# A change to a kernel

A Trainium2 kernel in raw Bass. Each change is traced through the code before it is run; then its result is given, and at the end why.

## The inputs

From the reference program:

~~~python
D_MODEL = 2048
BATCH = 1
SEQ = 256
DEPTH = 1
MIX_WIDTH = D_MODEL
HEAD_DIM = 128
ATTN_WIDTH = MIX_WIDTH // 2
ATTN_HEADS = ATTN_WIDTH // HEAD_DIM
POOL_WIDTH = MIX_WIDTH - ATTN_WIDTH
POOL_WINDOWS = (2, 4, 8, 16)
POOL_GROUPS = len(POOL_WINDOWS)
POOL_GROUP_WIDTH = POOL_WIDTH // POOL_GROUPS
IN_WIDTH = 3 * ATTN_WIDTH + POOL_WIDTH
MOBA_BLOCK = 256
MOBA_TOPK = 3
Q_CHUNK = 64
REL_BUCKETS = 32
REL_MAX_DIST = 1024
D_FF = 256 * ((8 * D_MODEL // 3 + 255) // 256)
CONV_WIDTH = 3
EPS = 1e-6
NEG = -1e30
DEPTH_2 = 2
N_META = 16
GRID_W = 64
EPS_2 = 1e-5
N_EVEN = (DEPTH_2 + 1) // 2
N_ODD = DEPTH_2 // 2
SSD_HEAD_DIM = 64
SSD_WIDTH = D_MODEL
SSD_HEADS = SSD_WIDTH // SSD_HEAD_DIM
SSD_GROUPS = 8
SSD_STATE = 128
SSD_GN = SSD_GROUPS * SSD_STATE
SSD_CONV = 5
SSD_CONV_CH = SSD_WIDTH + 2 * SSD_GN
CHUNK = 128
CONV_WIDTH_2 = D_MODEL
CONV_KERNEL = 31
IN_E = sum(IN_E_SIZES)
OUT_E = SSD_WIDTH + CONV_WIDTH_2
NA_HEAD_DIM = 64
NA_WIDTH = D_MODEL
NA_KH = 8
NA_KW = 16
def setup_inputs(seed=0):
    out = dict(first_inputs(seed))
    for name, value in second_inputs(seed + 1).items():
        if name != "x":
            out[name + "_2"] = value
    return out
def setup_inputs(seed=0):
    import zlib
    import numpy as np
    out = dict(_drawn_inputs(seed))
    spreads = {}
    factors = {'attn_norm_g': 3.832,
     'q_norm_g': 8.0,
     'k_norm_g': 8.0,
     'ffn_norm_g': 3.633,
     'conv_b': 7.642,
     'e_norm_g_2': 3.909,
     'e_conv_b_2': 3.938,
     'e_ssd_norm_g_2': 6.029,
     'e_dw_b_2': 8.0,
     'e_ln_g_2': 8.0,
     'e_ln_b_2': 8.0,
     'o_norm_g_2': 8.0,
     'o_rpb_2': 8.0,
     'final_norm_g_2': 22.183,
     'e_D_2': 64.0}
    for name, (base, spread) in spreads.items():
        noise = np.random.default_rng([zlib.crc32(name.encode()), seed]).standard_normal(out[name].shape)
        drawn = base * np.exp(spread * noise) if base else spread * noise
        out[name] = __import__('jax').numpy.asarray(drawn.astype(out[name].dtype))
    for name, factor in factors.items():
        out[name] = (out[name] * factor).astype(out[name].dtype)
    return out
~~~

## The kernel

This version passes the check below. Parts that the changes do not touch are left out, as marked.

~~~python
from contextlib import ExitStack
import concourse.bass as bass
import numpy as np
from concourse import mybir
P = 128
D = 2048
KT = D // P
META = 16
SEQ = 256
TOK = META + SEQ
HEADS = 8
FF = 5632
FT = FF // P
RING = 4
CW = 8 * P
LEAD = 3
# ... lines 17 to 19 left out
TAPS = 31
# ... lines 21 to 27 left out
ADD, SUB, MUL, MAX = ALU.add, ALU.subtract, ALU.mult, ALU.max
# ... lines 29 to 50 left out
DW = (432, 656)
YSEGS = (((0, 0, 272), (P, 272, 144), (2 * P, 416, 16)), ((0, 0, 128), (0, 128, 256), (0, 384, 272)))
def program(nc, io):
    ctx = ExitStack()
    with ctx:
        base = 16512
        arena = [base]
        def at(name, cols, dtype=F32, offset=None):
            size = 2 if dtype == BF16 else 4
            shape, n = [P, cols], cols * size
            if offset is None:
                offset = arena[0]
                arena[0] += -(-n // 32) * 32
            return nc.alloc_sbuf_tensor_at(name, shape, dtype, offset=offset)
        raw = [at(f"raw{s}", CW) for s in range(RING)]
        whi = [at(f"whi{s}", CW, F32R) for s in range(RING)]
        wlo = [at(f"wlo{s}", CW, F32R) for s in range(RING)]
# ... lines 68 to 70 left out
        Y = arena[0]
# ... lines 72 to 84 left out
        U = arena[0]
# ... lines 86 to 110 left out
        yah = at("yah", KT * TOK, F32R, Y)
        yal = at("yal", KT * TOK, F32R, Y + 17408)
        cx = at("cx", 32 * TOK, F32, Y + 34816)
        zb = at("zb", KT * TOK, F32, Y + 34816)
        uc = at("uc", KT * TOK, F32, Y + 52224)
        ybh = at("ybh", KT * TOK, F32R, Y + 52224)
        ybl = at("ybl", KT * TOK, F32R, Y + 34816)
        w = Y + 69632
# ... lines 119 to 127 left out
        dtr = at("dtr", 3 * 64, F32, U + 1088)
        acsr = at("acsr", 3 * 64, F32, U + 1088 + 768)
        xr = [at(f"xr{n}", 3 * SEQ, F32, w + n * 3072) for n in range(2)]
        cbm = [at(f"cbm{n}", DW[n], F32, w + 6144 + n * 1728) for n in range(2)]
# ... lines 132 to 146 stand in the diff
        mean = at("mean", TOK, F32, w + 7744)
        lacc = at("lacc", TOK, F32, w + 8832)
        lrs = at("lrs", TOK, F32, w + 9920)
        ars = at("ars", TOK, F32, w + 11008)
        lt = at("lt", TOK, F32, w + 12096)
        le = at("le", TOK, F32, w + 13184)
        yt = at("yt", TOK, F32, w + 14272)
        lsq = at("lsq", 2 * TOK, F32, w + 15360)
        oh = at("oh", KT * SEQ, F32R, Y)
        ol = at("ol", KT * SEQ, F32R, Y + 16384)
        n0 = Y + 34816
# ... lines 158 to 168 left out
        nez = at("nez", SEQ, F32, n0 + 18240)
        no = at("no", SEQ, F32, n0 + 19264)
        result = at("result", KT * SEQ, F32, n0 + 20480)
        brows = nc.dram_tensor("bias_rows", (P, HEADS * 384), F32, kind="Internal").ap()
# ... lines 173 to 178 stand in the diff
                sems[name] = ctx.enter_context(nc.semaphore(name))
            return sems[name]
        for s_ in range(RING):
            sem(f"raw_in{s_}")
        def chunk(phase, i, j):
            return i * PHASES[phase][1] + (first(phase, 1) + j)
        def turn(phase, i, j):
            return i * (PHASES[phase][1] // RING) + (first(phase, 1) + j) // RING
# ... lines 187 to 190 left out
        def wait_chunk_done(eng, phase, i, j):
            eng.wait_ge(sem("chunk_done"), chunk(phase, i, j) + (1 + RING))
        def wait_lo(eng, phase, i, j):
            eng.wait_ge(sem("lo_done"), chunk(phase, i, j) + (1 + RING))
        class Chain:
# ... lines 196 to 198 left out
            def begin(self, i=0, per=0, start=0):
                self.i, self.per, self.start, self.k = i, per, start, 0
            def mark(self, ins):
                ins.then_inc(self.sem, 1)
                self.k += 1
            def wait(self, back=0):
                n = self.base + self.k - back
                if self.per:
                    n = self.i * self.per + (n - self.start * self.per)
                self.eng.wait_ge(self.sem, n)
            def link(self, ins):
                self.mark(ins)
                self.wait()
            def end(self, n=1):
                assert self.per in (0, self.k), f"{self.k} steps, not {self.per}"
                self.base += n * self.k
                self.begin()
        def tok(t, k, i, per, off, n, wide=TOK):
            if isinstance(i, int):
                o = (per * i + k) * wide + off
                return t[:, o:o + n]
            return t[:, bass.ds(i * (per * wide) + (k * wide + off), n)]
# ... lines 221 to 225 left out
        def ncol(t, k, i, per, rows=P):
# ... lines 227 to 232 left out
        def _(sp):
# ... lines 234 to 236 left out
            sp.dma_start(raw[0][:, :], io["w_qkvp"][0][:, 0:CW]).then_inc(sem("raw_in0"), 16)
            sp.dma_start(x[:, half:2 * half], io["x_tok"][:, half:2 * half]).then_inc(sem("x_in2"), 16)
            def load(phase, i, j, weights, tiles, k, off, width):
                s = j % RING
                sp.wait_ge(sem("lo_done"), chunk(phase, i, j) + 1)
                n = i * tiles + k
                src = weights[n] if isinstance(n, int) else \
                    weights[bass.ds(n, 1), :, :].rearrange("a p n -> p (a n)")
                sp.dma_start(raw[s][:, 0:width], src[:, off:off + width]).then_inc(sem(f"raw_in{s}"), 16)
# ... lines 246 to 278 left out
            def rpb_row(n):
                src = bass.AP(tensor=io["rpb"].tensor, offset=(4 + n) * P,
                              ap=[[15 * P, 2 * NPAIR], [0, 64], [1, P]])
                sp.dma_start(nrows[:, n].rearrange("h (q n) -> h q n", q=64),
                             src).then_inc(sem("nrows_out"), 16)
# ... lines 284 to 299 left out
            with sp.Fori(0, NPAIR) as i:
                for j in range(4):
                    load("na", i, j, io["w_na"], 4, j // 2, (j % 2) * CW, CW)
                sp.wait_ge(sem("chunk_done"), chunk("na", 0, 0) + RING)
                sp.wait_ge(sem("btr_free"), i * 2 + 2)
                for h in range(2):
                    for half in range(2):
                        rows = nrows[bass.ds(i * 2 + h, 1), 1 - half:7 - half, 63:63 + 64 * (P - 1)]
                        rows = rows.rearrange("a r (q n) -> q (a r) n", n=P - 1)[:, :, 0:64]
                        sp.dma_start(btr[64 * half:64 * half + 64, 384 * h:384 * h + 384].rearrange(
                            "q (r n) -> q r n", r=6), rows).then_inc(sem("btr_in"), 16)
# ... lines 311 to 313 left out
            for n in range(4):
                sp.wait_ge(sem("result_ready"), 4 * (n + 1))
                o = slice(n * 4 * SEQ, (n + 1) * 4 * SEQ)
# ... lines 317 to 319 left out
        def _(pool):
            pool.sem_inc(sem("btr_free"), 2)
            def decay_rows(g, v, dst):
                k, d = divmod(v, 2)
# ... lines 324 to 358 stand in the diff
                for h in range(2):
                    o = slice(384 * h, 384 * h + 384)
                    ins = nc.gpsimd.tensor_tensor(btm[:, o], btr[:, o], cmask[:, :], ADD)
                    ins.then_inc(sem("btr_free"), 1)
        @block.scalar
        def _(act):
# ... lines 365 to 372 left out
            def split(phase, i, j, lead=LEAD):
                s = (j + lead) % RING
                act.wait_ge(sem(f"raw_in{s}"), turn(phase, i, j + lead) * 16 + 16)
                act.wait_ge(sem("chunk_done"), chunk(phase, i, j) + (lead + 1))
                A.copy(whi[s][:, :], raw[s][:, :]).then_inc(sem("hi_done"), 1)
            def evacuated(phase, i, k):
                act.wait_ge(sem("bank_free"), tile(phase, i, k) + 3)
            def square(src, k, n):
                act.wait_ge(sem("acc_done"), n + 1)
                A.activation(sq[:, k * TOK:k * TOK + TOK], src, ACT.Square).then_inc(sem("sq_done"), 1)
# ... lines 383 to 386 left out
            def gate(out, src, func, ready, scale=1.0):
                A.activation(out, src, func, scale=scale).then_inc(sem(ready), 1)
# ... lines 389 to 411 left out
            for j in range(LEAD):
# ... lines 413 to 421 left out
                A.copy(whi[j][:, :], raw[j][:, :]).then_inc(sem("hi_done"), 1)
# ... lines 423 to 484 left out
            A.activation(ea[0:64, 0:1], vcol("a_log", rows=64), ACT.Exp)
            A.activation(dtb[0:64, :], dta[0:64, :], ACT.Exp, scale=-1.0).then_inc(sem("dt_exp"), 1)
            def xbc(i, before):
                split("xbc", i, 0)
                if before:
                    act.wait_ge(sem("c5_ready"), i * 2)
                    gate(tok(cx, -1, i, 2, 0, TOK), c5[1][:, :], ACT.Silu, "cx_ready")
                split("xbc", i, 1)
                split("xbc", i, 2)
                act.wait_ge(sem("c5_ready"), i * 2 + 1)
                gate(tok(cx, 0, i, 2, 0, TOK), c5[0][:, :], ACT.Silu, "cx_ready")
                split("xbc", i, 3)
            table(SILU)
            xbc(0, False)
            with act.Fori(1, 16) as i:
                xbc(i, True)
# ... lines 501 to 507 stand in the diff
                    act.wait_ge(sem("y_done"), i * 4 + (v + 1))
                    for h in range(2):
                        for n, ((rows, o, w_), (t0, _, _)) in enumerate(zip(SEGS[1], YSEGS[1])):
                            ins = A.activation(eb[0:rows, h * DW[1] + o:h * DW[1] + o + w_],
                                               rows_of[v][0:rows, h * TOK + t0:h * TOK + t0 + w_],
                                               ACT.Relu, scale=-1.0,
                                               bias=ncol(acsr, n * 64 + 32 + 2 * k + h, i, 4, rows))
                    ins.then_inc(sem("folded"), 1)
# ... lines 516 to 522 stand in the diff
                             scale=(1.0, -1.0)[d]).then_inc(sem("e_done"), 1)
            def zexp(i, k):
                evacuated("ssd", i, k)
# ... lines 526 to 549 stand in the diff
                    split("glu", i, j)
# ... lines 551 to 565 stand in the diff
            for j in range(4):
                split("outa", 0, j)
            with act.Fori(0, 8) as i:
                for k in range(2):
                    act.wait_ge(sem("ln_diff"), i * 2 + (k + 1))
                    act.wait_ge(sem("ln_acc"), i * 2 + (k + 1))
                    A.activation(lsq[:, k * TOK:k * TOK + TOK], tok(uc, k, i, 2, 0, TOK),
                                 ACT.Square).then_inc(sem("ln_sq"), 1)
            norm(4)
            ch.end()
            def outa(i, splits):
                for j in range(4):
                    if splits:
                        split("outa", i, j)
                    if j in (0, 2):
                        act.wait_ge(sem("lt_ready"), i * 2 + (j // 2 + 1))
                        gate(le[:, :], lt[:, :], ACT.Silu, "le_ready")
# ... lines 583 to 627 left out
        def _(pe):
            T = nc.tensor
            pe.sem_inc(sem("chunk_done"), RING)
# ... lines 631 to 645 left out
            def stream_x(phase, i, j, off=0, n=TOK):
                product(phase, i, j, j // 2, xh, xl, ktiles(j), TOK, off, n, j % 2 == 0, j % 2 == 1)
# ... lines 648 to 722 left out
            stream_x("up", 0, 0, META, SEQ)
            pe.wait_ge(sem("xs_ready"), 16 + 16)
            stream_x("up", 0, 1, META, SEQ)
            pe.wait_ge(sem("acc_done"), 2 + 32)
            norm(1)
            stream_x("up", 0, 2, META, SEQ)
            stream_x("up", 0, 3, META, SEQ)
            with pe.Fori(1, 44) as i:
                for j in range(4):
                    stream_x("up", i, j, META, SEQ)
            with pe.Fori(0, 8) as i:
# ... lines 734 to 736 left out
                    product("down", i, j, j // 6, fh, fl, kts, SEQ, 0, SEQ, j % 6 == 0, j % 6 == 5)
            for j in range(4):
                pe.wait_ge(sem("xs_ready"), 32 + 4 * (j + 1))
                if j == 3:
# ... lines 741 to 749 stand in the diff
                            ident[0:64, 0:64])
# ... lines 751 to 756 stand in the diff
                T.matmul(bank[6][:, 0:TOK], bg[:, 0:P], c_all, start=True, stop=True)
                T.matmul(bank[7][:, 0:TOK], bg[:, P:2 * P], c_all, start=True, stop=True)
                T.matmul(bank[5][0:16, 0:TOK], bg[:, 2 * P:TOK], c_all, start=True, stop=True
                         ).then_inc(sem("cb_done"), 1)
                for k in range(2):
                    for n in range(2):
                        T.transpose(bank[4][:, n * SEQ + k * P:n * SEQ + k * P + P],
# ... lines 764 to 797 stand in the diff
            pe.wait_ge(sem("acc_done"), 2 + 64)
            norm(3)
            pe.wait_ge(sem("ya_ready"), 16)
# ... lines 801 to 807 stand in the diff
                            j % 2 == 1)
            outa(0)
            pe.wait_ge(sem("ln_acc"), 2 + 16)
            T.matmul(bank[2][:, 0:TOK], ones[:, :], lacc[:, :], start=True,
                     stop=True).then_inc(sem("ss_done"), 1)
            with pe.Fori(1, 8) as i:
                outa(i)
            with pe.Fori(0, 8) as i:
# ... lines 816 to 887 left out
        def _(dve):
            V = nc.vector
            ch = Chain(dve, "vector_steps")
            dve.sem_inc(sem("lo_done"), RING)
            dve.sem_inc(sem("bank_free"), 2)
            dve.sem_inc(sem("acc_done"), 2)
            dve.sem_inc(sem("ln_acc"), 2)
            dve.sem_inc(sem("btm_free"), 1)
            def split(phase, i, j, lead=LEAD):
                s = (j + lead) % RING
                dve.wait_ge(sem("hi_done"), chunk(phase, i, j) + (lead + 1))
                V.tensor_tensor(wlo[s][:, :], raw[s][:, :], whi[s][:, :].bitcast(F32),
                                SUB).then_inc(sem("lo_done"), 1)
# ... lines 901 to 907 left out
            def both(src, hi_, lo_, gain):
                ch.link(V.tensor_scalar(hi_, src, gain, None, MUL))
                return V.scalar_tensor_tensor(out=lo_, in0=src, scalar=gain, in1=hi_.bitcast(F32),
                                              op0=MUL, op1=SUB)
# ... lines 912 to 914 left out
            def add_square(k, n):
                dve.wait_ge(sem("sq_done"), n + 1)
                dve.wait_ge(sem("acc_done"), n + 2)
                V.tensor_tensor(acc[:, :], acc[:, :], sq[:, k * TOK:k * TOK + TOK],
                                ADD).then_inc(sem("acc_done"), 1)
# ... lines 920 to 924 left out
            def norm(n, out, e, src=None, temp=acc):
                dve.wait_ge(sem("ss_done"), n + 1)
                V.tensor_scalar(nv[:, :], bank[2][:, 0:TOK], 1.0 / D, e, MUL,
                                ADD).then_inc(sem("nv_ready"), 1)
# ... lines 929 to 934 left out
            for half in range(2):
                dve.wait_ge(sem(("x_in", "x_in2")[half]), 16)
                with dve.Fori(4 * half, 4 * half + 4) as i:
                    for k in range(2):
                        dve.wait_ge(sem("xh_ready"), i * 2 + (k + 1))
                        V.scalar_tensor_tensor(out=tok(xl, k, i, 2, 0, TOK), in0=tok(x, k, i, 2, 0, TOK),
                                               scalar=vcol("g_attn", k, i, 2),
                                               in1=tok(xh, k, i, 2, 0, TOK).bitcast(F32),
                                               op0=MUL, op1=SUB).then_inc(sem("xs_ready"), 1)
                        add_square(k, i * 2 + k)
                for s in ((0,), (1, 2))[half]:
                    dve.wait_ge(sem("hi_done"), s + 1)
                    V.tensor_tensor(wlo[s][:, :], raw[s][:, :], whi[s][:, :].bitcast(F32),
                                    SUB).then_inc(sem("lo_done"), 1)
# ... lines 949 to 981 left out
            def qkv(i, attn):
# ... lines 983 to 998 left out
                V.tensor_scalar(vq[:, :], bank[2][:, :], 1.0 / P, EPS1, MUL,
                                ADD).then_inc(sem("vq_ready"), 1)
# ... lines 1001 to 1028 left out
            def mix(g, src, shift):
                w_ = 2 << g
                for k in range(2):
# ... lines 1032 to 1035 left out
                    ins = V.scalar_tensor_tensor(out=praw[:, m:m + SEQ], in0=src[:, t:t + SEQ],
# ... lines 1037 to 1048 left out
            for n in range(8):
                dve.wait_ge(sem("pool_mm"), n + 1)
                src, o = pbank("pool", n)[:, 0:SEQ], slice((8 + n) * SEQ, (9 + n) * SEQ)
                gain = vcol("pool_scale", n)
                ch.link(V.tensor_scalar(fh[:, o], src, gain, None, MUL))
                V.scalar_tensor_tensor(out=fl[:, o], in0=src, scalar=gain, in1=fh[:, o].bitcast(F32),
                                       op0=MUL, op1=SUB).then_inc(sem("bank_free"), 1)
            dve.wait_ge(sem("bank_free"), tile("pool", 0, 7) + 3)
            for n in range(8):
                dve.sem_inc(sem("y_ready"), 1)
# ... lines 1059 to 1100 left out
            with dve.Fori(0, 44) as i:
# ... lines 1102 to 1112 left out
                both_of(cg[:, :], tok(fh, 0, i, 1, 0, SEQ, SEQ),
                        tok(fl, 0, i, 1, 0, SEQ, SEQ)).then_inc(sem("f_ready"), 1)
# ... lines 1115 to 1141 left out
            V.tensor_tensor(acs[32:64, :], dta[32:64, :], acs[32:64, :],
                            SUB).then_inc(sem("acs_ready"), 1)
            for n in range(2):
                ch.mark(V.memset(pad5[n][:, 0:2], 0.0))
                ch.link(V.memset(pad5[n][:, TOK + 2:TOK + 4], 0.0))
            ch.end()
            def conv5(i, k):
                split("xbc", i, 2 * k)
                split("xbc", i, 2 * k + 1)
                scaled("xbc", i, 2 * k + 1, k, pad5[k][:, 2:TOK + 2], rs[0])
                def c(n):
                    return vcol("conv5", 6 * k + n, i, 12)
                if not isinstance(i, int):
                    dve.wait_ge(sem("cx_ready"), i * 2 + (k - 1))
                ch.link(V.tensor_scalar(c5[k][:, :], pad5[k][:, 0:TOK], c(0), c(5), MUL, ADD))
                for n in range(1, 5):
                    ins = V.scalar_tensor_tensor(out=c5[k][:, :], in0=pad5[k][:, n:n + TOK],
                                                 scalar=c(n), in1=c5[k][:, :], op0=MUL, op1=ADD)
# ... lines 1160 to 1198 stand in the diff
                    for n, ((rows, o, w_), (t0, _, _)) in enumerate(zip(SEGS[d], YSEGS[d])):
                        m0 = 0 if d == 0 else (3 - n) * P
                        ins = V.tensor_tensor(cbm[d][0:rows, o:o + w_],
                                              bank[(6, 7, 5)[n]][0:rows, t0:t0 + w_],
                                              tri[0:rows, m0:m0 + w_], MUL)
                ch.link(ins)
            def turned(i):
                dve.wait_ge(sem("y_done"), i * 4 + 2)
                for d in range(2):
                    dt_ = dtr[:, 96 * d + 12 * i:96 * d + 12 * i + 12] if isinstance(i, int) else \
                        dtr[:, bass.ds(i * 12 + 96 * d, 12)]
                    dt_ = dt_.rearrange("p (h n) -> p n h", n=3)
                    for k in range(2):
                        V.tensor_tensor(
                            xr[d][0:16, 2 * SEQ + k * P:2 * SEQ + k * P + P].rearrange("p (h c) -> p h c", h=2),
                            bank[6 + k][0:16, TOK:TOK + P].rearrange("p (h c) -> p h c", h=2),
                            dt_[0:16, 2, 2 * k:2 * k + 2].unsqueeze(2).to_broadcast([16, 2, 64]), MUL)
                    V.tensor_tensor(
                        xr[d][:, 0:2 * SEQ].rearrange("p (n h c) -> p n h c", n=2, h=4),
# ... lines 1218 to 1292 stand in the diff
                                                  MUL, ADD)
                        elif n == 1:
# ... lines 1295 to 1319 stand in the diff
            ch.end()
            for j in range(1, 4):
                split("outa", 0, j)
            with dve.Fori(0, 8) as i:
                for k in range(2):
                    uct = tok(uc, k, i, 2, 0, TOK)
                    V.tensor_tensor(uct, uct, mean[:, :], SUB).then_inc(sem("ln_diff"), 1)
                for k in range(2):
                    dve.wait_ge(sem("ln_sq"), i * 2 + (k + 1))
                    dve.wait_ge(sem("ln_acc"), i * 2 + (k + 2))
                    V.tensor_tensor(lacc[:, :], lacc[:, :], lsq[:, k * TOK:k * TOK + TOK],
                                    ADD).then_inc(sem("ln_acc"), 1)
            norm(4, lrs, EPS2)
            ch.end()
            def outa(i, splits):
                for k in range(2):
                    if splits:
                        split("outa", i, 2 * k)
                    uct, zbt = tok(uc, k, i, 2, 0, TOK), tok(zb, k, i, 2, 0, TOK)
                    ch.link(V.scalar_tensor_tensor(out=lt[:, :], in0=uct, scalar=vcol("ln_g", k, i, 2),
                                                   in1=lrs[:, :], op0=MUL, op1=MUL))
                    V.tensor_scalar(lt[:, :], lt[:, :], vcol("ln_b", k, i, 2), None,
                                    ADD).then_inc(sem("lt_ready"), 1)
                    if splits:
                        split("outa", i, 2 * k + 1)
                    wait_chunk_done(dve, "outa", i, 2 * k + 1)
                    freed("outa", i, k, V.tensor_tensor(yt[:, :], pbank("outa", k)[:, 0:TOK],
                                                        ars[:, :], MUL))
# ... lines 1348 to 1352 left out
                    both_of(lt[:, :], tok(ybh, k, i, 2, 0, TOK),
                            tok(ybl, k, i, 2, 0, TOK)).then_inc(sem("yb_ready"), 1)
# ... lines 1355 to 1366 left out
            def nsoft_in(i, u):
# ... lines 1368 to 1373 left out
                ins = V.tensor_tensor(nsc[b_][:, META:TOK], bank[3 + b_][:, META:TOK],
# ... lines 1375 to 1468 left out
def _layout(i):
# ... lines 1470 to 1476 left out
    c31 = _cols(np.concatenate([i["e_dw_w_2"][0], i["e_dw_b_2"]], axis=0))
# ... lines 1478 to 1492 left out
    z_b, v_, g_ = (at_dt + 64 + D * k for k in range(3))
    w_dt = np.concatenate([e_in[:, at_dt:at_dt + 64], np.zeros((D, 64), f)], axis=1)
    glu = [_tiles(e_in[:, o:o + D]) for o in (g_, v_, z_b)]
    glu = np.stack(glu, axis=1).reshape(-1, P, D)
# ... lines 1497 to 1529 left out
def kernel(**inputs):
# ... lines 1531 to 1535 left out
    io = {k: nc.dram_tensor(k, a.shape, mybir.dt.from_np(a.dtype), kind="ExternalInput").ap()
          for k, a in arrays.items()}
    io["out"] = nc.dram_tensor("out", (P, KT * SEQ), F32, kind="ExternalOutput").ap()
# ... lines 1539 to 1542 left out
~~~

## The check

Each version is built for the chip and then run in the instruction-level simulator with its race detector on. The run must end, and the outputs must be finite and agree with the reference within bounds. A version can fail by a data race, a semaphore race, a deadlock, NaN or inf, wrong values, a read of memory that it has not written, or a refusal by the build. The simulator fills memory that was never written with NaN and refuses most reads of bytes that still belong to an earlier tile. The race detector takes semaphore waits and drains, with what follows from them, as order. Queue order serves between TensorE's matmuls and transposes, except in the row-tile case below; on another engine it does not order a compute instruction's write after an earlier compute instruction's read, whatever the distance. It also counts as data races, when nothing orders them, two engines on one PSUM bank and 32-partition quadrant, reads included; two matmuls from different row tiles of one tiling mode into one bank and quadrant; and two Pool instructions in which different Q7 cores both read or both write the same 16 partitions, the cores being counted from each operand's start partition. A wait on an engine's compute instruction covers its earlier compute instructions. Most reads of SBUF or PSUM bytes last written under another tensor's name are refused, padding included.

## Change 1, to the kernel above

~~~diff
--- before.py
+++ after.py
@@ -132,15 +132,15 @@
         ef = at("ef", 2 * DW[0], F32, w + 10496)
         eb = at("eb", 2 * DW[1], F32, w + 13952)
         ez = at("ez", TOK, F32, w + 19200)
-        nst_ = at("nst_", 12, F32, w + 20288)
         za, bg = [nv, nt], rs[1]
         xs = [at(f"xs{n}", TOK, F32, U + 2624 + n * 1088) for n in range(2)]
+        efa = [ef, at("ef_a", 2 * DW[0], F32, Y + 8 * TOK * 4)]
+        efb = [ef, at("ef_b", 2 * DW[0], F32, Y + 34816 + 24 * TOK * 4)]
         bca = [at(f"bca{v}", 2 * TOK, F32, Y + 17408 + (8 + 2 * v) * TOK * 4) for v in range(4)]
-        bcb = [at(f"bcb{v}", 2 * TOK, F32, Y + 34816 + (0, 2, 4, 16)[v] * TOK * 4) for v in range(4)]
+        bcb = [at(f"bcb{v}", 2 * TOK, F32, Y + 34816 + (0, 2, 18, 16)[v] * TOK * 4) for v in range(4)]
         gt = at("gt", TOK, F32, w)
         vt2 = at("vt2", TOK, F32, w + 1088)
         zt = at("zt", TOK, F32, w + 2176)
-        eg = at("eg", TOK, F32, w + 3264)
         c31 = at("c31", TOK, F32, w + 4352)
         u31 = at("u31", TOK + 30, F32, w + 5440)
         lsum = at("lsum", TOK, F32, w + 6656)
@@ -173,6 +173,8 @@
         arows = nc.dram_tensor("decay_rows", (64, TOK), F32, kind="Internal").ap()
         nrows = nc.dram_tensor("rpb_rows", (2 * NPAIR, 7, 64 * P), F32, kind="Internal").ap()
         bank = [ctx.enter_context(nc.psum_tensor(f"bank{n}", [P, 512], F32)) for n in range(8)]
+        tapped, peg, pez, psum_l = ([bank[3][:, 0:TOK], bank[4][:, 0:TOK]], bank[5][:, 0:TOK],
+                                    bank[6][:, 0:TOK], bank[7][:, 0:TOK])
         sems = {}
         def sem(name):
             if name not in sems:
@@ -324,35 +326,54 @@
                 row = arows[32 * d + 4 * g + 2 * k:32 * d + 4 * g + 2 * k + 2, :]
                 row = row.rearrange("h n -> (h n)").unsqueeze(0).to_broadcast([P, 2 * TOK])
                 nc.gpsimd.dma_start(dst[v][:, :], row).then_inc(sem(f"bc_in{v}"), 16)
-            def clamp(i, v, rows_of):
+            def clamp(i, v):
+                rows_of, e_ = ((bca, efa), (bcb, efb))[i // 4]
                 pool.wait_ge(sem(f"bc_in{v}"), i * 16 + 16)
-                pool.wait_ge(sem("y_done"), i * 4 + (v + 1))
-                pool.wait_ge(sem("nst_ready"), i + 1)
+                if i:
+                    pool.wait_ge(sem("y_done"), i * 4 + (v - 1))
                 for h in range(2):
                     for n, ((rows, o, w_), (t0, _, _)) in enumerate(zip(SEGS[0], YSEGS[0])):
+                        c = n * 64 + 4 * i + v + h
                         ins = nc.gpsimd.tensor_scalar(
-                            ef[0:rows, h * DW[0] + o:h * DW[0] + o + w_],
+                            e_[v // 2][0:rows, h * DW[0] + o:h * DW[0] + o + w_],
                             rows_of[v][0:rows, h * TOK + t0:h * TOK + t0 + w_],
-                            nst_[0:rows, n * 4 + v + h:n * 4 + v + h + 1], 0.0, ADD, ALU.min)
+                            acsr[0:rows, c:c + 1], 0.0, SUB, ALU.min)
                 ins.then_inc(sem("clamped"), 1)
-            def group(i, here, there):
-                for v in (0, 2):
-                    clamp(i, v, here)
-                    pool.wait_ge(sem("clamped"), i * 2 + (v // 2 + 1))
-                    decay_rows(i + 1, v, there)
-                    pool.wait_ge(sem("folded"), i * 2 + (v // 2 + 1))
-                    decay_rows(i + 1, v + 1, there)
             pool.wait_ge(sem("acs_ready"), 1)
             nc.gpsimd.dma_start(arows[:, :], acs[0:64, :]).then_inc(sem("acs_out"), 16)
             pool.wait_ge(sem("acs_out"), 16)
             for v in range(4):
                 decay_rows(0, v, bca)
-            for i in range(7):
+            pool.wait_ge(sem("dtr_ready"), 1)
+            for i in range(8):
+                there = bca if i < 3 else bcb
+                clamp(i, 0)
                 if i == 3:
-                    pool.wait_ge(sem("ya_ready"), 6)
-                group(i, bca if i < 4 else bcb, bca if i < 3 else bcb)
-            clamp(7, 0, bcb)
-            clamp(7, 2, bcb)
+                    pool.wait_ge(sem("ya_ready"), 4)
+                    pool.wait_ge(sem("staged"), 4)
+                if i < 7:
+                    pool.wait_ge(sem("clamped"), 2 * i + 1)
+                    decay_rows(i + 1, 0, there)
+                if i:
+                    pool.wait_ge(sem("folded"), 2 * i)
+                    decay_rows(i, 3, bca if i < 4 else bcb)
+                if i == 4:
+                    pool.wait_ge(sem("efb_ready"), 2)
+                clamp(i, 2)
+                if i < 7:
+                    pool.wait_ge(sem("clamped"), 2 * i + 2)
+                    decay_rows(i + 1, 2, there)
+                    pool.wait_ge(sem("folded"), 2 * i + 1)
+                    decay_rows(i + 1, 1, there)
+            def split(phase, i, j, lead=LEAD):
+                s = (j + lead) % RING
+                pool.wait_ge(sem("hi_done"), chunk(phase, i, j) + (lead + 1))
+                nc.gpsimd.tensor_tensor(wlo[s][:, :], raw[s][:, :], whi[s][:, :].bitcast(F32),
+                                        SUB).then_inc(sem("lo_done"), 1)
+            pool.wait_ge(sem("lo_done"), chunk("glu", 0, 0) + (LEAD + RING))
+            with pool.Fori(0, 8) as i:
+                for j in range(12):
+                    split("glu", i, j)
             with pool.Fori(0, NPAIR) as i:
                 pool.wait_ge(sem("btr_in"), i * 64 + 64)
                 pool.wait_ge(sem("btm_free"), i + 1)
@@ -501,7 +522,7 @@
             act.wait_ge(sem("c5_ready"), 32)
             gate(tok(cx, 31, 0, 2, 0, TOK), c5[1][:, :], ACT.Silu, "cx_ready")
             table(EXP_TANH)
-            def decay(i, v, rows_of):
+            def decay(i, v, rows_of, e_of):
                 k, d = divmod(v, 2)
                 if d:
                     act.wait_ge(sem(f"bc_in{v}"), i * 16 + 16)
@@ -516,7 +537,7 @@
                     act.wait_ge(sem("folded"), i * 2 + (k + 1))
                 else:
                     act.wait_ge(sem("clamped"), i * 2 + (k + 1))
-                e_ = (ef, eb)[d][:, :].rearrange("p (h n) -> p h n", h=2)
+                e_ = (e_of[k], eb)[d][:, :].rearrange("p (h n) -> p h n", h=2)
                 wide = SEGS[d][2][1]
                 A.activation(e_[:, :, 0:wide], e_[:, :, 0:wide], ACT.Exp, scale=(1.0, -1.0)[d])
                 A.activation(e_[0:16, :, wide:DW[d]], e_[0:16, :, wide:DW[d]], ACT.Exp,
@@ -526,24 +547,27 @@
                 gate(ez[:, :], za[k][:, :], ACT.Tanh, "ez_ready", 0.5)
             def ysquare(i, k):
                 act.wait_ge(sem("y1_ready"), i * 2 + (k + 1))
-                square(za[k][:, :], k, i * 2 + (16 * 3 + k))
-            def group(i, rows_of):
+                square(za[k % 2][:, :], k % 2, i * 2 + (16 * 3 + k))
+            def group(i, rows_of, e_of, before=True):
+                decay(i, 0, rows_of, e_of)
                 split("ssd", i, 0)
-                decay(i, 0, rows_of)
+                decay(i, 1, rows_of, e_of)
                 split("ssd", i, 1)
-                decay(i, 1, rows_of)
+                decay(i, 2, rows_of, e_of)
+                split("ssd", i, 2)
+                if before:
+                    ysquare(i, -1)
                 zexp(i, 0)
-                split("ssd", i, 2)
-                decay(i, 2, rows_of)
+                decay(i, 3, rows_of, e_of)
                 ysquare(i, 0)
                 split("ssd", i, 3)
-                decay(i, 3, rows_of)
                 zexp(i, 1)
-                ysquare(i, 1)
-            with act.Fori(0, 4) as i:
-                group(i, bca)
+            group(0, bca, efa, False)
+            with act.Fori(1, 4) as i:
+                group(i, bca, efa)
             with act.Fori(4, 8) as i:
-                group(i, bcb)
+                group(i, bcb, efb)
+            ysquare(8, -1)
             table(SIGMOID)
             def glu(i, before):
                 for j in range(12):
@@ -551,15 +575,15 @@
                     m, jj = divmod(j, 6)
                     if jj == 3:
                         evacuated("glu", i, 3 * m)
-                        gate(eg[:, :], gt[:, :], ACT.Sigmoid, "eg_ready")
+                        gate(peg, gt[:, :], ACT.Sigmoid, "eg_ready")
                     if jj == 1 and (m or before):
                         evacuated("glu", i, 3 * m - 1)
-                        gate(le[:, :], zt[:, :], ACT.Sigmoid, "ezb_ready")
+                        gate(pez, zt[:, :], ACT.Sigmoid, "ezb_ready")
             glu(0, False)
             with act.Fori(1, 8) as i:
                 glu(i, True)
             evacuated("glu", 7, 5)
-            gate(le[:, :], zt[:, :], ACT.Sigmoid, "ezb_ready")
+            gate(pez, zt[:, :], ACT.Sigmoid, "ezb_ready")
             table(EXP_LN)
             norm(3)
             ch.end()
@@ -741,9 +765,9 @@
                     pe.wait_ge(sem("acc_done"), 2 + 48)
                     norm(2)
                 product("dt", 0, j, 0, xh, xl, ktiles(j, 4, 16, 4), TOK, 0, TOK, j == 0, j == 3)
-            with pe.Fori(0, 16) as i:
-                for j in range(4):
-                    stream_x("xbc", i, j)
+            pe.sem_inc(sem("y_done"), 2)
+            for j in range(4):
+                stream_x("xbc", 0, j)
             pe.wait_ge(sem("acs_ready"), 1)
             for n in range(3):
                 T.transpose(bank[3][0:BK[n], 64 * n:64 * n + 64], dtx[0:64, n * P:n * P + BK[n]],
@@ -751,6 +775,9 @@
                 ins = T.transpose(bank[4][0:BK[n], 64 * n:64 * n + 64], acs[0:64, n * P:n * P + BK[n]],
                                   ident[0:64, 0:64])
             ins.then_inc(sem("dt_turned"), 1)
+            with pe.Fori(1, 16) as i:
+                for j in range(4):
+                    stream_x("xbc", i, j)
             def similarity(i):
                 pe.wait_ge(sem("staged"), i + 1)
                 c_all = tok(cx, 24, i, 1, 0, TOK)
@@ -764,34 +791,38 @@
                                     xs[k][:, n * P:n * P + P], ident[:, :])
                     ins = T.transpose(bank[6 + k][0:16, TOK:TOK + P], xs[k][:, 2 * P:TOK], ident[:, :])
                 ins.then_inc(sem("xt_done"), 1)
-            def outputs(i, v):
+            def outputs(i, v, e_of):
                 pe.wait_ge(sem("m_ready"), i * 4 + (v + 2))
                 k, d = divmod(v, 2)
                 for h in range(2):
                     for n, (t0, o, w_) in enumerate(YSEGS[d]):
                         c = n * SEQ + k * P + 64 * h
                         ins = T.matmul(bank[2 + k][64 * h:64 * h + 64, t0:t0 + w_], xr[d][:, c:c + 64],
-                                       (ef, eb)[d][:, h * DW[d] + o:h * DW[d] + o + w_],
+                                       (e_of[k], eb)[d][:, h * DW[d] + o:h * DW[d] + o + w_],
                                        start=d == 0 and n == 0, stop=d == 1 and n == 2)
                 ins.then_inc(sem("y_done"), 1)
-            def group(i, more):
-                stream_x("ssd", i, 0)
-                stream_x("ssd", i, 1)
+            def group(i, e_of, more=True):
                 pe.wait_ge(sem("xr_ready"), i * 2 + 1)
-                outputs(i, 0)
+                outputs(i, 0, e_of)
                 stream_x("ssd", i, 2)
                 pe.wait_ge(sem("xr_ready"), i * 2 + 2)
-                outputs(i, 1)
+                outputs(i, 1, e_of)
                 if more:
                     similarity(i + 1)
-                outputs(i, 2)
+                outputs(i, 2, e_of)
                 stream_x("ssd", i, 3)
-                outputs(i, 3)
-            pe.sem_inc(sem("y_done"), 2)
+                outputs(i, 3, e_of)
+                if more:
+                    stream_x("ssd", i, 4)
+                    stream_x("ssd", i, 5)
             similarity(0)
-            with pe.Fori(0, 7) as i:
-                group(i, True)
-            group(7, False)
+            stream_x("ssd", 0, 0)
+            stream_x("ssd", 0, 1)
+            with pe.Fori(0, 4) as i:
+                group(i, efa)
+            with pe.Fori(4, 7) as i:
+                group(i, efb)
+            group(7, efb, False)
             with pe.Fori(0, 8) as i:
                 for j in range(12):
                     stream_x("glu", i, j)
@@ -801,7 +832,7 @@
             def outa(i):
                 for j in range(4):
                     if j == 2 and isinstance(i, int):
-                        pe.wait_ge(sem("lsum_ready"), 16)
+                        pe.wait_ge(sem("lsum_ready"), 1)
                         T.matmul(bank[3][:, 0:TOK], ones[:, :], lsum[:, :], start=True,
                                  stop=True).then_inc(sem("mean_done"), 1)
                     product("outa", i, j, j // 2, yah, yal, ktiles(j), TOK, 0, TOK, j % 2 == 0,
@@ -1160,39 +1191,33 @@
                     if n < 4:
                         ch.link(ins)
                 ins.then_inc(sem("c5_ready"), 1)
+            for e_ in efa:
+                for h in range(2):
+                    ch.mark(V.memset(e_[:, h * DW[0] + 416:h * DW[0] + 432], 0.0))
+            for h in range(2):
+                ch.mark(V.memset(eb[:, h * DW[1] + 384:h * DW[1] + 656], 0.0))
             conv5(0, 0)
             conv5(0, 1)
-            ch.end()
-            with dve.Fori(1, 16) as i:
+            dve.wait_ge(sem("dt_turned"), 1)
+            by_head = dtr[:, :].rearrange("p (g n) -> p n g", n=3)
+            ch.link(V.memset(acsr[:, P:P + 64], 0.0))
+            V.tensor_copy(by_head[:, 0:2, :], bank[3][:, 0:P].rearrange("p (n g) -> p n g", n=2))
+            V.tensor_copy(by_head[0:16, 2, :], bank[3][0:16, P:P + 64])
+            V.tensor_copy(acsr[:, 0:P], bank[4][:, 0:P])
+            V.tensor_copy(acsr[0:16, P:P + 64], bank[4][0:16, P:P + 64]).then_inc(sem("dtr_ready"), 1)
+            dve.wait_ge(sem("dtr_ready"), 1)
+            ch.end()
+            dve.sem_inc(sem("m_ready"), 1)
+            with dve.Fori(1, 15) as i:
                 ch.begin(i, 8, 1)
                 conv5(i, 0)
                 conv5(i, 1)
-            ch.end(15)
-            dve.wait_ge(sem("cx_ready"), 32)
-            dve.wait_ge(sem("dt_turned"), 1)
-            by_head = dtr[:, :].rearrange("p (g n) -> p n g", n=3)
-            V.tensor_copy(by_head[:, 0:2, :], bank[3][:, 0:P].rearrange("p (n g) -> p n g", n=2))
-            V.tensor_copy(by_head[0:16, 2, :], bank[3][0:16, P:P + 64])
-            ch.link(V.memset(acsr[:, P:P + 64], 0.0))
-            ch.mark(V.tensor_copy(acsr[:, 0:P], bank[4][:, 0:P]))
-            ch.mark(V.tensor_copy(acsr[0:16, P:P + 64], bank[4][0:16, P:P + 64]))
-            for d in range(2):
-                ch.mark(V.memset(xr[d][:, 2 * SEQ:3 * SEQ], 0.0))
-            for h in range(2):
-                ch.mark(V.memset(ef[:, h * DW[0] + 416:h * DW[0] + 432], 0.0))
-                ch.mark(V.memset(eb[:, h * DW[1] + 384:h * DW[1] + 656], 0.0))
-            ch.wait()
-            ch.end()
-            dve.sem_inc(sem("m_ready"), 1)
-            def staged(i):
+            ch.end(14)
+            def staged(i, tiles=32):
+                dve.wait_ge(sem("cx_ready"), tiles)
                 V.tensor_copy(bg[:, :], tok(cx, 16, i, 1, 0, TOK))
                 V.tensor_copy(xs[0][:, :], tok(cx, 0, i, 2, 0, TOK))
                 V.tensor_copy(xs[1][:, :], tok(cx, 1, i, 2, 0, TOK)).then_inc(sem("staged"), 1)
-            def shifts(i):
-                src = acsr[:, :].rearrange("p (n d g) -> p n d g", n=3, d=2)
-                g_ = slice(4 * i, 4 * i + 4) if isinstance(i, int) else bass.ds(i * 4, 4)
-                V.tensor_scalar(nst_[:, :].rearrange("p (n g) -> p n g", n=3), src[:, :, 0, g_], -1.0, None,
-                                MUL).then_inc(sem("nst_ready"), 1)
             def masked(i):
                 dve.wait_ge(sem("xt_done"), i + 1)
                 for d in range(2):
@@ -1218,75 +1243,90 @@
                         bank[4][:, :].rearrange("p (n h c) -> p n h c", n=2, h=4),
                         dt_[:, 0:2, :].unsqueeze(3).to_broadcast([P, 2, 4, 64]),
                         MUL).then_inc(sem("xr_ready"), 1)
-            def weights(i, v):
+            def weights(i, v, e_of):
                 k, d = divmod(v, 2)
                 dve.wait_ge(sem("e_done"), i * 4 + (v + 1))
-                e_ = (ef, eb)[d][:, :].rearrange("p (h n) -> p h n", h=2)
+                e_ = (e_of[k], eb)[d][:, :].rearrange("p (h n) -> p h n", h=2)
                 for rows, o, w_ in SEGS[d]:
                     s_ = cbm[d][0:rows, o:o + w_].unsqueeze(1).to_broadcast([rows, 2, w_])
                     ins = V.tensor_tensor(e_[0:rows, :, o:o + w_], e_[0:rows, :, o:o + w_], s_, MUL)
                 ins.then_inc(sem("m_ready"), 1)
             def gated(i, k):
+                m = k % 2
                 dve.wait_ge(sem("ez_ready"), i * 2 + (k + 1))
-                ch.link(V.scalar_tensor_tensor(out=za[k][:, :], in0=ez[:, :], scalar=1.0,
-                                               in1=za[k][:, :], op0=ADD, op1=MUL))
+                ch.link(V.scalar_tensor_tensor(out=za[m][:, :], in0=ez[:, :], scalar=1.0,
+                                               in1=za[m][:, :], op0=ADD, op1=MUL))
                 dve.wait_ge(sem("y_done"), i * 4 + (2 * k + 4))
                 ch.link(V.scalar_tensor_tensor(out=ez[:, :], in0=tok(cx, k, i, 2, 0, TOK),
                                                scalar=vcol("d_skip", k, i, 2),
-                                               in1=bank[2 + k][:, 0:TOK], op0=MUL, op1=ADD))
-                V.scalar_tensor_tensor(out=za[k][:, :], in0=ez[:, :], scalar=0.5, in1=za[k][:, :],
+                                               in1=bank[2 + m][:, 0:TOK], op0=MUL, op1=ADD))
+                V.scalar_tensor_tensor(out=za[m][:, :], in0=ez[:, :], scalar=0.5, in1=za[m][:, :],
                                        op0=MUL, op1=MUL).then_inc(sem("y1_ready"), 1)
                 dve.wait_ge(sem("y1_ready"), i * 2 + (k + 1))
-                both(za[k][:, :], tok(yah, k, i, 2, 0, TOK), tok(yal, k, i, 2, 0, TOK),
+                both(za[m][:, :], tok(yah, k, i, 2, 0, TOK), tok(yal, k, i, 2, 0, TOK),
                      vcol("g_ssd", k, i, 2)).then_inc(sem("ya_ready"), 1)
                 dve.wait_ge(sem("ya_ready"), i * 2 + (k + 1))
-                add_square(k, i * 2 + (16 * 3 + k))
-            def group(i, more):
+                add_square(m, i * 2 + (16 * 3 + k))
+            def group(i, e_of, before=True, more=True):
+                masked(i)
+                weights(i, 0, e_of)
+                turned(i)
                 split("ssd", i, 0)
-                masked(i)
-                weights(i, 0)
-                turned(i)
+                if before:
+                    gated(i, -1)
                 split("ssd", i, 1)
-                weights(i, 1)
+                weights(i, 1, e_of)
                 if more:
                     staged(i + 1)
                 scaled("ssd", i, 1, 0, za[0][:, :], rs[0])
+                weights(i, 2, e_of)
                 split("ssd", i, 2)
-                weights(i, 2)
                 gated(i, 0)
-                if more:
-                    shifts(i + 1)
                 split("ssd", i, 3)
-                weights(i, 3)
+                weights(i, 3, e_of)
                 scaled("ssd", i, 3, 1, za[1][:, :], rs[0])
-                gated(i, 1)
-            staged(0)
-            shifts(0)
-            with dve.Fori(0, 7) as i:
-                ch.begin(i, 7)
-                group(i, True)
-            ch.end(7)
-            group(7, False)
+            staged(0, 25)
+            conv5(15, 0)
+            conv5(15, 1)
+            dve.wait_ge(sem("c5_ready"), 32)
+            for d in range(2):
+                ch.mark(V.memset(xr[d][:, 2 * SEQ:3 * SEQ], 0.0))
+            ch.wait()
+            ch.end()
+            group(0, efa, before=False)
+            ch.end()
+            with dve.Fori(1, 3) as i:
+                ch.begin(i, 7, 1)
+                group(i, efa)
+            ch.end(2)
+            dve.wait_ge(sem("xt_done"), 4)
+            for h in range(2):
+                V.memset(efb[1][:, h * DW[0] + 416:h * DW[0] + 432], 0.0).then_inc(sem("efb_ready"), 1)
+            group(3, efa)
+            ch.end()
+            with dve.Fori(4, 7) as i:
+                ch.begin(i, 7, 4)
+                group(i, efb)
+            ch.end(3)
+            group(7, efb, more=False)
+            gated(8, -1)
             ch.end()
             ch.mark(V.memset(u31[:, 0:15], 0.0))
             ch.mark(V.memset(u31[:, TOK + 15:TOK + 30], 0.0))
             ch.mark(V.memset(lacc[:, :], 0.0))
-            ch.link(V.memset(lsum[:, :], 0.0))
+            ch.link(V.memset(psum_l, 0.0))
             ch.end()
             with dve.Fori(0, 8) as i:
-                ch.begin(i, 2 * (1 + TAPS + 1 + 1))
+                ch.begin(i, 2 * (1 + TAPS + 1 + 1 + 1))
                 for m in range(2):
-                    split("glu", i, 6 * m)
-                    split("glu", i, 6 * m + 1)
                     scaled("glu", i, 6 * m + 1, 3 * m, gt[:, :], rs[0])
-                    split("glu", i, 6 * m + 2)
-                    split("glu", i, 6 * m + 3)
                     scaled("glu", i, 6 * m + 3, 3 * m + 1, vt2[:, :], rs[0])
                     dve.wait_ge(sem("eg_ready"), i * 2 + (m + 1))
-                    ch.link(V.tensor_tensor(u31[:, 15:TOK + 15], vt2[:, :], eg[:, :], MUL))
+                    ch.link(V.tensor_tensor(u31[:, 15:TOK + 15], vt2[:, :], peg, MUL))
                     uct = tok(uc, m, i, 2, 0, TOK)
                     def tap(n):
-                        out = uct if n % 2 == 0 else c31[:, :]
+                        acc_ = tapped[n % 2]
+                        out = c31[:, :] if n == TAPS - 2 else acc_
                         src, c = u31[:, n:n + TOK], vcol("conv31", 32 * m + n, i, 64)
                         if n == 0:
                             ins = V.tensor_scalar(out, src, c, vcol("conv31", 32 * m + TAPS, i, 64),
@@ -1295,25 +1335,23 @@
                             ins = V.tensor_scalar(out, src, c, None, MUL)
                         else:
                             ch.wait(back=1)
-                            ins = V.scalar_tensor_tensor(out=out, in0=src, scalar=c, in1=out, op0=MUL,
+                            ins = V.scalar_tensor_tensor(out=out, in0=src, scalar=c, in1=acc_, op0=MUL,
                                                          op1=ADD)
                         ch.mark(ins)
-                    for n in range(8):
+                    for n in range(16):
                         tap(n)
-                    split("glu", i, 6 * m + 4)
-                    for n in range(8, 16):
-                        tap(n)
-                    split("glu", i, 6 * m + 5)
                     scaled("glu", i, 6 * m + 5, 3 * m + 2, zt[:, :], rs[0])
                     for n in range(16, TAPS):
                         tap(n)
                     ch.wait()
-                    ch.link(V.tensor_tensor(uct, uct, c31[:, :], ADD))
-                    V.tensor_tensor(lsum[:, :], lsum[:, :], uct, ADD).then_inc(sem("lsum_ready"), 1)
+                    ch.link(V.tensor_tensor(uct, tapped[0], c31[:, :], ADD))
+                    ch.link(V.tensor_tensor(psum_l, psum_l, uct, ADD))
                     dve.wait_ge(sem("ezb_ready"), i * 2 + (m + 1))
-                    ch.link(V.tensor_tensor(tok(zb, m, i, 2, 0, TOK), zt[:, :], le[:, :], MUL))
+                    ch.link(V.tensor_tensor(tok(zb, m, i, 2, 0, TOK), zt[:, :], pez, MUL))
             ch.end(8)
+            V.tensor_copy(lsum[:, :], psum_l).then_inc(sem("lsum_ready"), 1)
             norm(3, ars, EPS2)
+            dve.wait_ge(sem("lo_done"), chunk("outa", 0, 0) + (LEAD + RING))
             split("outa", 0, 0)
             dve.wait_ge(sem("mean_done"), 1)
             ch.link(V.tensor_scalar(mean[:, :], bank[3][:, 0:TOK], 1.0 / D, None, MUL))
~~~

### Trace

1. Hunks in order.
 - Allocations: `nst_` and `eg` go; `ef_a` (3456 bytes at Y+8704) and `ef_b` (3456 at Y+34816+26112) come; `bcb2` moves from cx tiles 4-5 to 18-19.
 - `tapped`, `peg`, `pez`, `psum_l` name banks 3 to 7.
 - Pool: `clamp` subtracts `acsr` directly, DMA order changes, and Pool takes the glu `split`.
 - ACT: decay takes `e_of`; `ysquare` of the odd tile moves one group later; sigmoids write PSUM.
 - PE: `dt_turned` transposes move after xbc 0; ssd chunks 0 and 1 are prefetched as j=4,5; `lsum_ready` 16 becomes 1.
 - DVE: memsets and dtr/acsr copies move early; conv5(15) is peeled; `gated(i,-1)` comes; the glu taps accumulate in PSUM.

2. `ef_a` lies over yah tiles 8 to 11 and serves groups 0-3. Tile 8 is first written by `gated(4,0)`. Before it DVE runs `gated(4,-1)`, which waits `y_done` 4*4-2+4 = 18. `y_done` starts at 2, so 18 means 16 outputs, all of groups 0-3. The reads of `ef_a` are over.

3. `ef_b` covers cx tiles 24 to 27 (27 in part), the C tiles of similarity 0-3. Its pad memset follows `xt_done` 4, raised by similarity(3). Pool's `clamp(4,2)` waits `efb_ready` 2, and two memsets give 2. Similarity(4) reads tile 28, clear of it. Every byte PE reads in it comes from the memset or the clamp, under that name.

4. `bcb` over cx: tiles 0-3 and 16-19. First DMA into it is at i=3, after `ya_ready` 4 (d_skip reads of tiles 0-3 done) and `staged` 4 (B tiles 16-19 copied). Enough for all four.

5. Clamp reuse: `y_done` >= 4i+v-1. For i=1, v=0: 3, thus outputs(0,0), the last reader of `ef`. For i=1, v=2: 5, thus outputs(0,2), the last reader of `ef_a`. For i=7, v=2: 29, or 27 outputs, ending at (6,2). `acsr` is read after `dtr_ready`, attached to its last copy. ACT reads `acsr` in decay(0,1) only after decay(0,0) waited `clamped`, so it too follows `dtr_ready`.

6. DMA rows: v=0,2 are refilled after `clamped`, v=1 after `folded` 2i+1, v=3 after `folded` 2i. Each `bc_in` gets 16 per group, matching `i * 16 + 16`.

7. Could the new orders deadlock? Trip i=1. DVE `gated(1,-1)` needs `sq_done` from ACT `ysquare(1,-1)`, which sits after decay 0-2 and splits 0-2. Split 2 needs chunk (1,1) done; PE prefetched it as ssd(0,5), whose lo part comes from split (0,2). Decay 2 needs `clamped` 4; Pool needs `folded` 2, given in ACT group 0. decay(1,1) needs `y_done` 6, outputs(0,3), which needs only group 0. ACT decay 3 waits `y_done` 8, outputs(1,1), which needs weights(1,1), after `gated(1,-1)`. No cycle. At i=3, Pool's `ya_ready` 4 and `staged` 4 come in DVE group 2, whose clamps are already issued.

8. Bank 3 is read by `gated(i,-1)` and restarted by outputs(i,2). That output waits `m_ready` 4i+4, from weights(i,2), issued by DVE after the read. Bank 2: weights(i,0) follows `gated(i-1,0)`. `za[1]` is refilled after `add_square` waited ACT's square; `ez` is rewritten after `y1_ready`. Ordered.

9. `masked(i)` now opens the group and rewrites `cbm[1]`, read by weights(i-1,3). `xt_done` reaches only weights(i-1,1). Is the write ordered after that read? Between them stands `scaled("ssd", i, 3, 1, ...)`, whose body is left out. conv5(0,0) reads `pad5` directly after `scaled` with no wait of its own, and outa reads on after `freed`; the chain count of 8 per conv5 pair leaves no chain step in it. The passing version therefore indicates a wait on its own `bank_free`, which covers the earlier weights. For `cbm[0]` the chunk 3 wait follows outputs(i-1,2) anyway.

10. conv5(15) is called with an int, so `if not isinstance(i, int)` skips the `cx_ready` 29 and 30 waits. Is c5 overwritten while ACT reads tiles 28 and 29? conv5(15,0) first waits `hi_done` for splits (15,0) and (15,1). ACT issues split (15,0) after the tile 28 gate, and split (15,1) after the tile 29 gate. A wait on ACT's instruction covers those reads, and `pad5` likewise. Closed without the skipped waits.

11. `staged(0, 25)`: tiles 0, 1, 16 and 24 are ready at 25. PE overwrites bank 4 in similarity(0) after `staged`, which follows the DVE copies out of banks 3 and 4. The xr tail memsets follow `c5_ready` 32, not `cx_ready` 32; offsets of `c5`, `pad5`, `dtx` and `acs` are left out, so overlap there and with the early ef/eb memsets cannot be read.

12. Chains: group 0 has 1+3 = 4 steps, others 7; `begin(i, 7, 1)` with `end(2)`, then 7, `begin(i, 7, 4)` with `end(3)`. Glu per m: 1+31+1+1+1 = 35, twice 70, as declared.

13. `lo_done` changes engine. Before glu it holds RING + chunk(glu,0,0) + 3, exactly Pool's first wait; DVE resumes at the same formula for outa. The increments never mix. Pool's wlo write follows `hi_done`, which follows `chunk_done`. Operands are SBUF, start partition 0, so Q7 cores keep their own partitions.

14. PSUM in glu: the Trainium skill allows one PSUM tensor input per VectorE instruction; taps, `u31`, `uct`, `psum_l` and `zb` have at most one each, all fp32 and 272 columns. Tap 29 reads bank 4 and writes `c31`; tap 30 ends in bank 3. ACT rewrites `peg` only after `bank_free` of the next gt, which DVE issues after reading `peg`; `pez` alike. The skill also forbids two engines in one bank and quadrant at once; these waits keep them apart. PE's mean matmul into bank 3 waits `lsum_ready` 1, after all taps.

15. No printed line gives a fault. The riskiest new access is the c5 write in conv5(15,0) without `cx_ready`, closed by `hi_done` of split (15,1); next is `cbm[1]`, closed through `scaled`. The hidden offsets leave some risk, mostly of a race. The forecast is a pass.

Verdict before the run: it passes the check (chance of passing: 71 in 100).

### Result

The version passed the check. It also gave the right result on a Trainium2 chip.

## Why change 1 passed

A near version failed with a data race:

~~~text
RaceCondition: Single-core race (core 0)
WRITE(xr0_121) without proper synchronization with prior op READ(pad51_108) which is DVE instruction #1456, but this WRITE is only synchronized with DVE instructions through #1455.
[cut]
~~~

From that version to this one:

~~~diff
--- before.py
+++ after.py
@@ -138,5 +138,5 @@
         efb = [ef, at("ef_b", 2 * DW[0], F32, Y + 34816 + 24 * TOK * 4)]
         bca = [at(f"bca{v}", 2 * TOK, F32, Y + 17408 + (8 + 2 * v) * TOK * 4) for v in range(4)]
-        bcb = [at(f"bcb{v}", 2 * TOK, F32, Y + 34816 + (0, 2, 4, 16)[v] * TOK * 4) for v in range(4)]
+        bcb = [at(f"bcb{v}", 2 * TOK, F32, Y + 34816 + (0, 2, 18, 16)[v] * TOK * 4) for v in range(4)]
         gt = at("gt", TOK, F32, w)
         vt2 = at("vt2", TOK, F32, w + 1088)
@@ -348,8 +348,8 @@
             for i in range(8):
                 there = bca if i < 3 else bcb
+                clamp(i, 0)
                 if i == 3:
-                    pool.wait_ge(sem("ya_ready"), 6)
-                    pool.wait_ge(sem("efb_ready"), 1)
-                clamp(i, 0)
+                    pool.wait_ge(sem("ya_ready"), 4)
+                    pool.wait_ge(sem("staged"), 4)
                 if i < 7:
                     pool.wait_ge(sem("clamped"), 2 * i + 1)
@@ -358,4 +358,6 @@
                     pool.wait_ge(sem("folded"), 2 * i)
                     decay_rows(i, 3, bca if i < 4 else bcb)
+                if i == 4:
+                    pool.wait_ge(sem("efb_ready"), 2)
                 clamp(i, 2)
                 if i < 7:
@@ -1287,4 +1289,5 @@
             conv5(15, 0)
             conv5(15, 1)
+            dve.wait_ge(sem("c5_ready"), 32)
             for d in range(2):
                 ch.mark(V.memset(xr[d][:, 2 * SEQ:3 * SEQ], 0.0))
@@ -1297,8 +1300,8 @@
                 group(i, efa)
             ch.end(2)
+            dve.wait_ge(sem("xt_done"), 4)
+            for h in range(2):
+                V.memset(efb[1][:, h * DW[0] + 416:h * DW[0] + 432], 0.0).then_inc(sem("efb_ready"), 1)
             group(3, efa)
-            for h in range(2):
-                ch.link(V.memset(efb[1][:, h * DW[0] + 416:h * DW[0] + 432], 0.0))
-            dve.sem_inc(sem("efb_ready"), 1)
             ch.end()
             with dve.Fori(4, 7) as i:
~~~

The near version broke at the peeled `conv5(15, 1)` followed by the memsets of `xr[d]`. Inside `conv5`, `if n < 4:` links only the earlier steps; the fifth one, which reads `pad5[1]`, carries just `.then_inc(sem("c5_ready"), 1)` and is not waited for. Before the change the memsets came after `dve.wait_ge(sem("cx_ready"), 32)`, and ACT had waited `c5_ready` 32 before that last gate. The change weakens the wait to `staged(0, 25)` and puts the memsets behind the convolution, with only the new `c5_ready` wait between them.

The near version lacked `dve.wait_ge(sem("c5_ready"), 32)`. Its message names a write of `xr0` against a read of `pad51`, DVE #1456, with order only through #1455. That fits the linked fourth step (#1455) and the unlinked fifth (#1456) of `conv5(15, 1)`: the message gives no source lines, but later chain waits cover every earlier trip's read of `pad5[1]`. The message also shows that the two tensors share bytes, which the print cannot show because `pad5`'s offset is left out. The inserted wait covers all 32 convolutions (16 trips of 2). The other lines that differ do not touch this pair. They remove a circular wait that the near version also held: at `i == 3` Pool waited `efb_ready` 1 before `clamp(3, 0)`, while DVE raised it only after `group(3, efa)`, which needs that clamp.

The deciding rule comes from the checker and the message: DVE queue order does not order a write after an earlier read. Whether this race would give wrong values on a chip was not run, and the Trainium skill measures only read-after-write there.

The trace in hindsight. The recounts hold: `y_done` 18 is 16 outputs, 29 is 27, group 0 has 4 chain steps and later groups 7, and glu has 2 times 35, which is 70.

Step 11 touched the deciding place: the memsets "follow `c5_ready` 32". It left the overlap open and did not name the unlinked last read of `pad5[1]`. Step 15 ranked the `c5` write first instead; step 10's closure of that holds.

Steps 9 and 11 rested on left-out lines (the body of `scaled`; the offsets of `pad5`, `c5`, `dtx` and `acs`). The pass settles both doubts for the simulator, and the chip run gave the right result.

To carry over. When a loop's last trip is peeled and a memset of another tensor moves behind it, check that the last unlinked DVE read is waited for before that write, because the two tensors may share bytes.
